# FFN block: earlier weight preparation for the first unit, in-place weight combinations, spare weight buffers for two opening products, and a later per-unit finish step

A Trainium2 kernel in Tile, reviewed for correctness before it was run.

## The reference

~~~python
import math
import jax, jax.numpy as jnp
from jax import lax
import numpy as np
D_MODEL = 1024
BATCH = 1
SEQ = 1024
DEPTH = 2
MIX_W = D_MODEL
SSD_HEAD_DIM = 64
SSD_INNER = MIX_W // 2
SSD_HEADS = SSD_INNER // SSD_HEAD_DIM
SSD_GROUPS = 2
SSD_HPG = SSD_HEADS // SSD_GROUPS
SSD_STATE = 128
SSD_CONV_K = 4
SSD_CHUNK = 256
SSD_CONV_CH = SSD_INNER + 2 * SSD_GROUPS * SSD_STATE
SSD_PROJ_W = SSD_INNER + SSD_CONV_CH + SSD_HEADS
POOL_W = MIX_W // 4
POOL_WINDOWS = (2, 4, 8, 16)
POOL_GROUPS = len(POOL_WINDOWS)
POOL_CH = POOL_W // POOL_GROUPS
ATT_HEAD_DIM = 64
ATT_W = MIX_W - SSD_INNER - POOL_W
ATT_HEADS = ATT_W // ATT_HEAD_DIM
ATT_PATTERNS = ((128, 1), (512, 4), (2048, 16))
ATT_BLOCK = 128
ROT_DIM = ATT_HEAD_DIM // 4
ROPE_THETA = 500000.0
IN_W = SSD_PROJ_W + POOL_W + 3 * ATT_W
FFN_DIM = 2816
FFN_CONV_K = 3
NORM_EPS = 1e-6
kernel_name = "hybrid_ssd_pool_dilated_attn_trunk"
F32 = jnp.float32
def rmsnorm(x, g):
    xf = x.astype(F32)
    y = xf * lax.rsqrt(jnp.mean(xf * xf, axis=-1, keepdims=True) + NORM_EPS)
    return (y * g.astype(F32)).astype(x.dtype)
def causal_dwconv(x, w, b):
    k, ch = w.shape
    y = lax.conv_general_dilated(x, w.astype(x.dtype)[:, None, :], window_strides=(1,),
                                 padding=[(k - 1, 0)], dimension_numbers=("NWC", "WIO", "NWC"),
                                 feature_group_count=ch)
    return y + b.astype(x.dtype)
def ssd_chunked(xs, da, bm, cm):
    b, s, g, j, p = xs.shape
    n = bm.shape[-1]
    pad = (-s) % SSD_CHUNK
    sp = s + pad
    nc = sp // SSD_CHUNK
    q = SSD_CHUNK
    xs = jnp.pad(xs, ((0, 0), (0, pad), (0, 0), (0, 0), (0, 0))).reshape(b, nc, q, g, j, p)
    da = jnp.pad(da, ((0, 0), (0, pad), (0, 0), (0, 0))).reshape(b, nc, q, g, j)
    bm = jnp.pad(bm, ((0, 0), (0, pad), (0, 0), (0, 0))).reshape(b, nc, q, g, n)
    cm = jnp.pad(cm, ((0, 0), (0, pad), (0, 0), (0, 0))).reshape(b, nc, q, g, n)
    a_cum = jnp.cumsum(da, axis=2)
    acs = jnp.moveaxis(a_cum, 2, -1)
    seg = acs[..., :, None] - acs[..., None, :]
    causal = jnp.tril(jnp.ones((q, q), dtype=bool))
    lmat = jnp.exp(jnp.where(causal, seg, -jnp.inf))
    cb = jnp.einsum("bclgn,bcsgn->bcgls", cm, bm)
    y_diag = jnp.einsum("bcgjls,bcsgjp->bclgjp", cb[:, :, :, None] * lmat, xs)
    decay_states = jnp.exp(a_cum[:, :, -1:] - a_cum)
    states = jnp.einsum("bclgn,bclgj,bclgjp->bcgjpn", bm, decay_states, xs)
    chunk_decay = jnp.exp(a_cum[:, :, -1])
    def step(h, inp):
        st, dec = inp
        return h * dec[..., None, None] + st, h
    h0 = jnp.zeros((b, g, j, p, n), xs.dtype)
    _, h_in = lax.scan(step, h0, (jnp.moveaxis(states, 1, 0), jnp.moveaxis(chunk_decay, 1, 0)))
    h_in = jnp.moveaxis(h_in, 0, 1)
    y_off = jnp.einsum("bclgn,bcgjpn,bclgj->bclgjp", cm, h_in, jnp.exp(a_cum))
    return (y_diag + y_off).reshape(b, sp, g, j, p)[:, :s]
def ssd_mixer(p_in, conv_w, conv_b, dt_bias, a_log, d_skip, norm_g):
    b, s, _ = p_in.shape
    z = p_in[..., :SSD_INNER].astype(F32)
    xbc = p_in[..., SSD_INNER:SSD_INNER + SSD_CONV_CH]
    dt = p_in[..., SSD_INNER + SSD_CONV_CH:].astype(F32)
    xbc = jax.nn.silu(causal_dwconv(xbc, conv_w, conv_b)).astype(F32)
    xs = xbc[..., :SSD_INNER].reshape(b, s, SSD_GROUPS, SSD_HPG, SSD_HEAD_DIM)
    bm = xbc[..., SSD_INNER:SSD_INNER + SSD_GROUPS * SSD_STATE].reshape(b, s, SSD_GROUPS, SSD_STATE)
    cm = xbc[..., SSD_INNER + SSD_GROUPS * SSD_STATE:].reshape(b, s, SSD_GROUPS, SSD_STATE)
    dt = jax.nn.softplus(dt + dt_bias.astype(F32)).reshape(b, s, SSD_GROUPS, SSD_HPG)
    a = -jnp.exp(a_log.astype(F32)).reshape(SSD_GROUPS, SSD_HPG)
    y = ssd_chunked(xs * dt[..., None], dt * a, bm, cm)
    y = y + d_skip.astype(F32).reshape(SSD_GROUPS, SSD_HPG, 1) * xs
    y = y.reshape(b, s, SSD_GROUPS, SSD_HPG * SSD_HEAD_DIM) * jax.nn.silu(z).reshape(b, s, SSD_GROUPS, -1)
    y = y * lax.rsqrt(jnp.mean(y * y, axis=-1, keepdims=True) + NORM_EPS)
    y = y * norm_g.astype(F32).reshape(SSD_GROUPS, -1)
    return y.reshape(b, s, SSD_INNER)
def pool_mixer(u, pool_w, pool_scale):
    b, s, _ = u.shape
    u = u.astype(F32).reshape(b, s, POOL_GROUPS, POOL_CH)
    cs = jnp.cumsum(u, axis=1)
    outs = []
    for gi, w in enumerate(POOL_WINDOWS):
        cg = cs[:, :, gi]
        lag = jnp.pad(cg, ((0, 0), (w, 0), (0, 0)))[:, :s]
        cnt = jnp.minimum(jnp.arange(1, s + 1), w).astype(F32)[None, :, None]
        outs.append((cg - lag) / cnt)
    pooled = jnp.stack(outs, axis=2)
    y = jnp.einsum("bsgc,gcd->bsgd", pooled - u, pool_w.astype(F32))
    return y.reshape(b, s, POOL_W) * pool_scale.astype(F32)
def partial_rope(t, cos, sin):
    half = ROT_DIM // 2
    t1, t2 = t[..., :half], t[..., half:ROT_DIM]
    c, s = cos[:, :, None], sin[:, :, None]
    return jnp.concatenate([t1 * c - t2 * s, t2 * c + t1 * s, t[..., ROT_DIM:]], axis=-1)
def dilated_branch(q, k, v, window, dilation):
    b, s, h, e = q.shape
    L = s // dilation
    steps = window // dilation
    n_prev = -(-steps // ATT_BLOCK)
    nb = -(-L // ATT_BLOCK)
    lp = nb * ATT_BLOCK
    def strided(t):
        t = t.reshape(b, L, dilation, h, e).transpose(0, 2, 3, 1, 4)
        t = jnp.pad(t, ((0, 0), (0, 0), (0, 0), (0, lp - L), (0, 0)))
        return t.reshape(b, dilation, h, nb, ATT_BLOCK, e)
    def band(t):
        tp = jnp.pad(t, ((0, 0), (0, 0), (0, 0), (n_prev, 0), (0, 0), (0, 0)))
        return jnp.concatenate([tp[:, :, :, j:j + nb] for j in range(n_prev + 1)], axis=4)
    qb, kb, vb = strided(q), strided(k), strided(v)
    kband, vband = band(kb), band(vb)
    sc = jnp.einsum("bdhnqe,bdhnke->bdhnqk", qb, kband) * (e ** -0.5)
    qi = jnp.arange(ATT_BLOCK)[:, None] + n_prev * ATT_BLOCK
    kj = jnp.arange((n_prev + 1) * ATT_BLOCK)[None, :]
    rel = qi - kj
    kpos = jnp.arange(nb)[:, None, None] * ATT_BLOCK + kj[None] - n_prev * ATT_BLOCK
    valid = (rel >= 0) & (rel <= steps) & (kpos >= 0)
    sc = jnp.where(valid, sc, -jnp.inf)
    m = jnp.max(sc, axis=-1, keepdims=True)
    p = jnp.exp(sc - m)
    l = jnp.sum(p, axis=-1)
    o = jnp.einsum("bdhnqk,bdhnke->bdhnqe", p, vband) / l[..., None]
    lse = m[..., 0] + jnp.log(l)
    o = o.reshape(b, dilation, h, lp, e)[:, :, :, :L].transpose(0, 3, 1, 2, 4).reshape(b, s, h, e)
    lse = lse.reshape(b, dilation, h, lp)[..., :L].transpose(0, 3, 1, 2).reshape(b, s, h)
    return o, lse
def dilated_attention(qkv, cos, sin):
    b, s, _ = qkv.shape
    qkv = qkv.astype(F32)
    q = partial_rope(qkv[..., :ATT_W].reshape(b, s, ATT_HEADS, ATT_HEAD_DIM), cos, sin)
    k = partial_rope(qkv[..., ATT_W:2 * ATT_W].reshape(b, s, ATT_HEADS, ATT_HEAD_DIM), cos, sin)
    v = qkv[..., 2 * ATT_W:].reshape(b, s, ATT_HEADS, ATT_HEAD_DIM)
    outs, lses = [], []
    for window, dilation in ATT_PATTERNS:
        o, lse = dilated_branch(q, k, v, window, dilation)
        outs.append(o)
        lses.append(lse)
    wts = jax.nn.softmax(jnp.stack(lses, axis=0), axis=0)
    o = jnp.einsum("rbsh,rbshe->bshe", wts, jnp.stack(outs, axis=0))
    return o.reshape(b, s, ATT_W)
def conv_ffn(h, up, conv_w, conv_b, down):
    hid = causal_dwconv(h @ up, conv_w, conv_b)
    g, u = jnp.split(hid, 2, axis=-1)
    return (jax.nn.silu(g) * u) @ down
def setup_inputs(seed: int = 0) -> dict:
    key = jax.random.key(seed)
    ks = jax.random.split(key, 24)
    nrm = lambda k, shape, scale: jax.random.normal(k, shape, F32) * scale
    dt = jnp.exp(jax.random.uniform(ks[9], (DEPTH, SSD_HEADS), F32) * (math.log(0.1) - math.log(0.001))
                 + math.log(0.001))
    return {
        "x": nrm(ks[0], (BATCH, SEQ, D_MODEL), 1.0),
        "c": nrm(ks[1], (BATCH, D_MODEL), 1.0),
        "positions": (jax.random.randint(ks[2], (BATCH, 1), 0, 1024, jnp.int32)
                      + jnp.arange(SEQ, dtype=jnp.int32)[None, :]),
        "ada_w": nrm(ks[3], (DEPTH, D_MODEL, 6 * D_MODEL), 0.5 * D_MODEL ** -0.5),
        "ada_b": nrm(ks[4], (DEPTH, 6 * D_MODEL), 0.02),
        "norm1_g": 1.0 + nrm(ks[5], (DEPTH, D_MODEL), 0.02),
        "w_in": nrm(ks[6], (DEPTH, D_MODEL, IN_W), D_MODEL ** -0.5),
        "ssd_conv_w": nrm(ks[7], (DEPTH, SSD_CONV_K, SSD_CONV_CH), SSD_CONV_K ** -0.5),
        "ssd_conv_b": nrm(ks[8], (DEPTH, SSD_CONV_CH), 0.02),
        "ssd_dt_bias": dt + jnp.log(-jnp.expm1(-dt)),
        "ssd_a_log": jnp.log(jax.random.uniform(ks[10], (DEPTH, SSD_HEADS), F32, 1.0, 16.0)),
        "ssd_d": 1.0 + nrm(ks[11], (DEPTH, SSD_HEADS), 0.02),
        "ssd_norm_g": 1.0 + nrm(ks[12], (DEPTH, SSD_INNER), 0.02),
        "pool_w": nrm(ks[13], (DEPTH, POOL_GROUPS, POOL_CH, POOL_CH), POOL_CH ** -0.5),
        "pool_scale": 1.0 + nrm(ks[14], (DEPTH, POOL_W), 0.02),
        "w_out": nrm(ks[15], (DEPTH, MIX_W, D_MODEL), MIX_W ** -0.5),
        "norm2_g": 1.0 + nrm(ks[16], (DEPTH, D_MODEL), 0.02),
        "ffn_up": nrm(ks[17], (DEPTH, D_MODEL, 2 * FFN_DIM), D_MODEL ** -0.5),
        "ffn_conv_w": nrm(ks[18], (DEPTH, FFN_CONV_K, 2 * FFN_DIM), FFN_CONV_K ** -0.5),
        "ffn_conv_b": nrm(ks[19], (DEPTH, 2 * FFN_DIM), 0.02),
        "ffn_down": nrm(ks[20], (DEPTH, FFN_DIM, D_MODEL), FFN_DIM ** -0.5),
        "final_g": 1.0 + nrm(ks[21], (D_MODEL,), 0.02),
    }
def reference(x, c, positions, ada_w, ada_b, norm1_g, w_in, ssd_conv_w, ssd_conv_b, ssd_dt_bias,
              ssd_a_log, ssd_d, ssd_norm_g, pool_w, pool_scale, w_out, norm2_g, ffn_up, ffn_conv_w,
              ffn_conv_b, ffn_down, final_g):
    inv_freq = ROPE_THETA ** (-jnp.arange(0, ROT_DIM, 2, dtype=F32) / ROT_DIM)
    ang = positions.astype(F32)[..., None] * inv_freq
    cos, sin = jnp.cos(ang), jnp.sin(ang)
    c_act = jax.nn.silu(c)
    a0 = SSD_PROJ_W
    a1 = SSD_PROJ_W + POOL_W
    for i in range(DEPTH):
        mod = (c_act @ ada_w[i] + ada_b[i])[:, None, :]
        sh1, sc1, g1, sh2, sc2, g2 = jnp.split(mod, 6, axis=-1)
        h = rmsnorm(x, norm1_g[i]) * (1.0 + sc1) + sh1
        proj = h @ w_in[i]
        y_ssd = ssd_mixer(proj[..., :a0], ssd_conv_w[i], ssd_conv_b[i], ssd_dt_bias[i],
                          ssd_a_log[i], ssd_d[i], ssd_norm_g[i])
        y_pool = pool_mixer(proj[..., a0:a1], pool_w[i], pool_scale[i])
        y_att = dilated_attention(proj[..., a1:], cos, sin)
        mix = jnp.concatenate([y_ssd, y_pool, y_att], axis=-1).astype(x.dtype)
        x = x + g2.dtype.type(1) * g1 * (mix @ w_out[i]) if False else x + g1 * (mix @ w_out[i])
        h = rmsnorm(x, norm2_g[i]) * (1.0 + sc2) + sh2
        x = x + g2 * conv_ffn(h, ffn_up[i], ffn_conv_w[i], ffn_conv_b[i], ffn_down[i])
    return rmsnorm(x, final_g)
_drawn_inputs = setup_inputs
def setup_inputs(seed=0):
    import zlib
    import numpy as np
    out = dict(_drawn_inputs(seed))
    spreads = {}
    factors = {'norm1_g': 5.718,
     'ssd_conv_b': 29.745,
     'ssd_d': 64.0,
     'ssd_norm_g': 48.961,
     'pool_scale': 8.0,
     'norm2_g': 6.903,
     'ffn_conv_b': 7.22,
     'final_g': 7.428}
    for name, (base, spread) in spreads.items():
        noise = np.random.default_rng([zlib.crc32(name.encode()), seed]).standard_normal(out[name].shape)
        drawn = base * np.exp(spread * noise) if base else spread * noise
        out[name] = __import__('jax').numpy.asarray(drawn.astype(out[name].dtype))
    for name, factor in factors.items():
        out[name] = (out[name] * factor).astype(out[name].dtype)
    return out
~~~

## The kernel before

This version passed the check below.

Parts that the change does not touch are left out, as marked.

~~~python
import math
from contextlib import ExitStack
import concourse.bass as bass
import concourse.tile as tile
from concourse import mybir
from concourse._compat import with_exitstack
F32 = mybir.dt.float32
F32R = mybir.dt.float32r
I32 = mybir.dt.int32
AF = mybir.ActivationFunctionType
ALU = mybir.AluOpType
PSUM = bass.MemoryType.PSUM
T = 1024
D = 1024
L = 2
EPS = 1e-6
NFF = 22
GROUPS = (4, 4, 4, 4, 2, 4)
ORDER = ("a1 A1 B0 a1 A1 C0 a3 A1 a2 A2 X0 A2 a3 A1 a1 X1 A1 a2 b1 z0 b2 s1 A1 B1 A1 b1 s1 b2 s1 A1 s1 b2 z1 "
         "s1 A1 b1 s3 b4 C1 A2 s1 A1 X3 A1 X2 A3 u0 m1 t1 A2 m1 t1 A1 t1 u1 A1 z2 p0 p1 o t1 z3 t2 x q1 t2 y "
         "q3 n1 v0 q3 n1 q1 v1")
START = "x0 x1 c0 h0 w0 S0 S1 C0 R0 R1 H0 X0 M0 c1 h1 w1 C1 H1 N1"
WP4 = 8 * 132
CUTS = ((0, 512, 1024), (0, 512, 1024), (0, 512, 768, 1024))
_COLS = [("n1g", 8), ("n2g", 8), ("adab", 48), ("cw", 32), ("cb", 8), ("sng", 4), ("psc", 2),
         ("dsk", 4), ("dtb", 8), ("alog", 8)]
_OFF = {}
# ... lines 28 to 31 left out
NPAR = _n
CH_B = (4, 8)
CH_C = (5, 9)
CH_XS = (6, 7, 10, 11)
CH_Z = (12, 13, 14, 15)
CH_U = (16, 17)
@with_exitstack
def tile_trunk(ctx, tc, xT_d, c_d, ck_d, adas_d, pos_d, par_d, pff_d, fg_d, adaw_d, win_d, wv_d, poolw_d, wout_d, up_d, down2_d, down_d,
# ... lines 40 to 44 left out
    const = ctx.enter_context(tc.tile_pool(name="const", bufs=1))
    hp = ctx.enter_context(tc.tile_pool(name="hp", bufs=16))
    iop = ctx.enter_context(tc.tile_pool(name="iop", bufs=16))
    p4p = ctx.enter_context(tc.tile_pool(name="p4p", bufs=3))
    p2p = ctx.enter_context(tc.tile_pool(name="p2p", bufs=3))
    rawp = ctx.enter_context(tc.tile_pool(name="rawp", bufs=2))
    whp = ctx.enter_context(tc.tile_pool(name="whp", bufs=4))
    wlp = ctx.enter_context(tc.tile_pool(name="wlp", bufs=4))
    smp = ctx.enter_context(tc.tile_pool(name="smp", bufs=2))
    psA = ctx.enter_context(tc.tile_pool(name="psA", bufs=2, space=PSUM))
    psB = ctx.enter_context(tc.tile_pool(name="psB", bufs=4, space=PSUM))
    drp = ctx.enter_context(tc.tile_pool(name="drp", bufs=1, space=bass.MemoryType.DRAM))
    nosync = mybir.DependencyInfo(mybir.DependencyClass.NoSync, mybir.DependencyReason.DATA)
    def after(ins, dep, info=nosync):
        if dep is not None:
            tc.add_manual_dep(ins.ins, dep.ins.name, info, reason="order of the phases")
        return ins
    def ht(name):
        return hp.tile([128, T], F32R, tag="h", name=name)
    def io(name, dt=F32):
        return iop.tile([128, T], dt, tag="io", name=name)
    def p4(name, dt=F32, n=T):
        return p4p.tile([128, WP4], dt, tag="p4", name=name)[:, 0:n]
    def p2(name, tag, bufs):
        return p2p.tile([128, 512], F32, tag=tag, name=name, bufs=bufs)
    def pa(name):
        return psA.tile([128, T], F32, tag="pa", name=name)
    def pb(name, tag):
        return psB.tile([128, 512], F32, tag=tag, name=name, bufs=2 if tag == "ps" else 1)
    def sm(name, n, tag=None, bufs=None):
        return smp.tile([128, n], F32, tag=tag or name, name=name, bufs=bufs or 1)
    HALF = (slice(0, 512), slice(512, 1024))
    PARTS = [[slice(a, b) for a, b in zip(p, p[1:])] for p in CUTS]
    ident = const.tile([128, 128], F32, name="ident")
    tri = const.tile([128, 128], F32, name="tri")
    ones = const.tile([128, 128], F32, name="ones")
    neg = const.tile([128, 512], F32, name="neg")
    crow = const.tile([128, 40], F32, name="crow")
    fg = const.tile([128, 8], F32, name="fg")
    eps = const.tile([128, 1], F32, name="eps")
    cact = const.tile([128, D], F32, name="cact")
    ccol = const.tile([128, 8], F32, name="ccol")
    par = [const.tile([128, NPAR], F32, name=f"par{l}") for l in range(L)]
    mod = [const.tile([128, 48], F32, name=f"mod{l}") for l in range(L)]
    mod2 = const.tile([128, 8], F32, name="mod2")
    acol = [const.tile([128, 16], F32, name=f"acol{l}") for l in range(L)]
# ... lines 91 to 102 left out
    def ada_col(l, j, take=None):
        for i in range(2):
            r = take("araw") if take else rawp.tile([128, 528], F32, tag="raw", name="araw")[:, 0:512]
# ... lines 106 to 119 left out
    def wcast(raw, n):
        hi = whp.tile([128, 528], F32R, tag="wh", name="whi")
        lo = wlp.tile([128, 528], F32R, tag="wl", name="wlo")
# ... lines 123 to 127 left out
    def vweights(l):
        return wload(wv_d[l, 0], 528) + wload(wv_d[l, 1], 528)
    def table(dep):
        return after(nc.scalar.preload_act_table_set("natural_log_exp_and_others"), dep)
    def rstd_from(ss_ps, n, out, tmp, tab):
# ... lines 133 to 136 left out
        dve.scalar_tensor_tensor(out, tmp, 1.5, out, ALU.add, ALU.mult)
    def square_add(acc, t, first, eng=dve):
        if first:
            return act.activation(acc, t, AF.Square)
# ... lines 141 to 185 left out
    def proj_half(w, ps, hi, lo, hf):
        gemm(ps[:, HALF[hf]], w, hi, lo, HALF[hf], range(8))
    def proj(src, hi, lo, name, begun=None):
        if begun:
            w, ps = begun
# ... lines 191 to 195 left out
    def wspare(raw, p4s):
# ... lines 197 to 199 left out
        else:
            hi, lo = [p2p.tile([128, 512], F32R, tag="th", name="wkeep", bufs=2)[:] for _ in range(2)]
# ... lines 202 to 204 left out
    def wraw(src, n):
        raw = rawp.tile([128, 528], F32, tag="raw", name="wraw")
# ... lines 207 to 283 left out
    posi = smp.tile([128, 64], I32, tag="dtsp", name="posi", bufs=1)
    nc.scalar.dma_start(posi, pos_d)
    trig_d = drp.tile([2, 8, 2, T], F32, name="trig_d")
    rope_d = drp.tile([128, T], F32, name="rope_d")
    nc.scalar.dma_start(tri, cmask_d[0, :, 128:256])
    nc.scalar.dma_start(neg, cmask_d[1, :, 0:512])
    nc.scalar.dma_start(fg, fg_d)
    nc.scalar.dma_start(par[1], par_d[1])
    x_d = drp.tile([8, 128, T], F32, name="x_d")
    def rope_table(dep):
# ... lines 294 to 299 left out
        MAGIC = 1.5 * 2.0 ** 23
        dve.tensor_scalar(kk_, ang, 1.0 / (2 * math.pi), MAGIC, op0=ALU.mult, op1=ALU.add)
        dve.tensor_scalar(kk_, kk_, MAGIC, None, op0=ALU.subtract)
        C1 = 6.28125
        C2 = 0.0019350051879882812
# ... lines 305 to 308 left out
        PI_ = 3.1415925
        dve.tensor_scalar(rr, rr, PI_, -PI_, op0=ALU.min, op1=ALU.max)
        after(act.activation(trig[:, 1, :], rr, AF.Sin), dep)
        dve.tensor_scalar(trig[:, 2, :], trig[:, 1, :], -1.0, None, op0=ALU.mult)
        dve.tensor_scalar(kk_, rr, math.pi / 2, -2 * math.pi, op0=ALU.is_gt, op1=ALU.mult)
# ... lines 314 to 316 left out
        for i, s, t in ((0, 0, 0), (0, 1, 0), (1, 0, 2), (1, 1, 1)):
            nc.gpsimd.dma_start(trig_d[i, :, s].rearrange("f (a t) -> f a t", t=64), trig[:, t, :])
    def mixer_start(l, hi, lo, wv):
        vs = [io(f"V{i}")[:].rearrange("p (b n) -> p b n", n=256) for i in range(2)]
        return {"l": l, "h": (hi, lo), "w": wv, "V": vs, "dt": sm("dtt", 64)}
    def vproj(st, blocks, tags):
# ... lines 323 to 330 left out
        for k in range(8):
            wh, wl = st["w"][k // 2]
            o = (k % 2) * 264
            for ps, b in zip(tiles, blocks):
                hc = hi[k][:, b * 128:(b + 1) * 128]
                lc = lo[k][:, b * 128:(b + 1) * 128]
                mm(ps, hc, wh[:, o:o + 264], start=k == 0, stop=False)
                mm(ps, hc, wl[:, o:o + 264], start=False, stop=False)
                mm(ps, lc, wh[:, o:o + 264], start=False, stop=k == 7)
        for ps, b in zip(tiles, blocks):
            r = act.copy(st["V"][b // 4][:, b % 4, :], ps[:, 0:256])
            dve.tensor_tensor(st["dt"][:, b * 8:b * 8 + 8], ps[:, 256:264], P(st["l"], "dtb", 0, 8), op=ALU.add)
        return r
    def layer(l, hi, lo, end, st):
        nonlocal x
        cwh = sm("cwh", 40)
        dve.tensor_scalar(cwh, par[l][:, _OFF["cw"]:_OFF["cw"] + 40], 0.5, None, op0=ALU.mult)
# ... lines 348 to 354 left out
        def rope(j):
            R = p4("R")
            at = [(qk[2 * j + i][48:80], 32 * i) for i in range(2)]
            for t, p in at:
                nc.gpsimd.dma_start(R[p:p + 32], t)
                for i in range(2):
                    nc.gpsimd.dma_start(R[64 + p + i:96 + p:2], t[1 - i::2])
            dve.tensor_tensor(R, R, rt, op=ALU.mult)
            dve.tensor_tensor(R[0:64], R[0:64], R[64:128], op=ALU.add)
            for t, p in at:
                nc.gpsimd.dma_start(t, R[p:p + 32])
        if l == 0:
            st = mixer_start(l, hi, lo, wv0)
            rope_table(vproj(st, range(8), ("pa", "pa", "ps", "ps", "pt", "po")))
        rt = io("rt")
        if l == 0:
            for i in range(2):
                for g in range(4):
                    p = 64 * i + 16 * g
                    nc.gpsimd.dma_start(rt[p:p + 16], trig_d[i].rearrange("f s t -> (f s) t"))
            nc.gpsimd.dma_start(rope_d, rt)
        else:
            nc.gpsimd.dma_start(rt, rope_d)
        qkproj(0)
        qkproj(1)
# ... lines 380 to 386 left out
        VX = io("VX")
        vx = VX[:].rearrange("p (r n) -> p r n", r=4)
        v_d = drp.tile([T, 256], F32, name=f"v_d{l}")
# ... lines 390 to 394 left out
        def vdiag(j):
            VY = io("VY")
            vy = VY[:].rearrange("p (i r n) -> p i r n", i=2, r=4)
            for hh in range(2):
                pr = slice(64 * hh, 64 * hh + 64)
                nc.gpsimd.memset(vy[pr, :, :, 64 - 64 * hh:128 - 64 * hh], 0.0)
                for i in range(2):
                    src = v_d[512 * i * (1 - hh):512 * i * (1 - hh) + 256].rearrange("(q r) n -> q r n", r=4)
# ... lines 403 to 414 left out
        dve.tensor_scalar(u2, u2, -1.0, None, op0=ALU.add)
        dve.tensor_tensor(u1, u1, u2, op=ALU.subtract)
        dve.tensor_tensor(u1, u1, rc, op=ALU.mult)
        dve.tensor_tensor(dtsp, dtsp, u1, op=ALU.add)
# ... lines 419 to 424 left out
        aps = pb("acsps", "pt")
        mm(aps[:, 0:64], tri, da, start=True, stop=True)
        mm(aps[:, 64:128], ones, da, start=True, stop=True)
        acs = sm("acs", 64)
        dve.tensor_copy(acs, aps[:, 0:64])
        cdec = sm("cdec", 64)
        act.activation(cdec, aps[:, 64:128], AF.Exp)
        dts = sm("dts", 64, tag="u1")
        dve.tensor_tensor(dts, aps[:, 64:128], acs, op=ALU.subtract)
        act.activation(dts, dts, AF.Exp)
        acs3 = acs[:].rearrange("p (b h) -> p b h", h=8)
        acs_d = drp.tile([8, 2, 512], F32, name=f"acs_d{l}")
        for hf in range(2):
# ... lines 438 to 441 left out
            act.copy(at[0:8], tp[0:8])
            nc.gpsimd.dma_start(acs_d[hf * 4:hf * 4 + 4].rearrange("c g (h t) -> (g h) c t", h=4),
                                at[0:8].rearrange("h (c t) -> h c t", c=4))
        dt3 = dtsp[:].rearrange("p (b h) -> p b h", h=8)
        ds3 = dts[:].rearrange("p (b h) -> p b h", h=8)
        cd3 = cdec[:].rearrange("p (b h) -> p b h", h=8)
        def stack(j):
# ... lines 449 to 453 left out
            for h in range(2):
# ... lines 455 to 457 left out
                act.copy(qq[h][b], q[a])
                dve.tensor_tensor(kk[h][b], k[a], kk[h][a].bitcast(F32), op=ALU.subtract)
                for c in (a, b):
                    dve.tensor_tensor(ql[h][c], q[a], qq[h][c].bitcast(F32), op=ALU.subtract)
            return qq, kk, ql
        def softmax(S, spans, stats, P):
            nm = sm("nm", 4, bufs=3)
            for c, (a, b, m, mx, ls) in enumerate(spans):
                dve.tensor_tensor_reduce(P[:, a:b], S[:, a:b], neg[:, m:m + b - a], 1.0, -3e38, ALU.add, ALU.max, mx)
            nv = nm[:, 0:len(spans)]
            dve.tensor_scalar(nv if len(stats.shape) == 2 else nv.rearrange("p (t h) -> p t h", h=2), stats, -0.125, None,
                              op0=ALU.mult)
            for c, (a, b, m, mx, ls) in enumerate(spans):
                act.activation(P[:, a:b], P[:, a:b], AF.Exp, bias=nm[:, c:c + 1], scale=0.125, accum_out=ls)
        def attention(j):
            qq, kk, ql = stack(j)
            vy = vdiag(j)
            OF, OT, OL = p4("OF", n=WP4), p4("OT", n=WP4), p4("OL", n=WP4)
# ... lines 476 to 481 left out
            for r in range(4):
                S = pb("S", "ps")
                P = p2("P", "pm", 2)
                spans = []
                for t, (o, n) in enumerate(((0, 64), (128, 192))):
                    for hh in range(2):
                        a = o + n * hh
                        mm(S[:, a:a + n], qc[hh][:, t, r, :], kc[hh][:, r, 0:n], start=True, stop=False)
                        mm(S[:, a:a + n], lc[hh][:, t, r, :], kc[hh][:, r, 0:n], start=False, stop=True)
                        spans.append((a, a + n, 256 + 64 * t, of[:, r, t, 128 + hh:129 + hh], of[:, r, t, 130 + hh:131 + hh]))
                softmax(S, spans, of[:, r, :, 128:130], P)
                tp = pb("PTp", "pt")
                for c, b in enumerate((0, 256, 128, 384)):
                    nc.tensor.transpose(tp[:, c * 128:c * 128 + 128], P[:, b:b + 128], ident)
                PT = p2("PT", "pt", 2)
                act.copy(PT, tp)
                O = pb("O", "po")
                mm(O[:, 0:128], PT[:, 0:128], vy[:, 0, r, :], start=True, stop=True)
                mm(O[:, 128:256], PT[:, 128:256], vy[:, 1, r, :], start=True, stop=False)
                for hh in range(2):
                    c = (2 * j + hh) * 64
# ... lines 503 to 506 left out
            o_d = drp.tile([T, 132], F32, name=f"o_d{l}{j}")
# ... lines 508 to 510 left out
            for i in range(8):
                k0, n = max(i - 1, 0) * 128, min(i + 1, 2) * 128
                qs = slice(i * 128, i * 128 + 128)
                S = pb("S", "ps")
                P = p2("P", "pm", 2)
                spans = []
                for hh in range(2):
                    a = n * hh
                    mm(S[:, a:a + n], qq[hh][:, qs], kk[hh][:, k0:k0 + n], start=True, stop=False)
                    mm(S[:, a:a + n], ql[hh][:, qs], kk[hh][:, k0:k0 + n], start=False, stop=True)
                    spans.append((a, a + n, 256 - n, ol[:, i, 128 + hh:129 + hh], ol[:, i, 130 + hh:131 + hh]))
                softmax(S, spans, ol[:, i, 128:130], P)
# ... lines 523 to 525 left out
                PT = p2("PT", "pt", 2)
                act.copy(PT[:, 0:2 * n], tp[:, 0:2 * n])
                O = pb("O", "po")
# ... lines 529 to 537 left out
            M = sm("M", 16).rearrange("p (b h) -> p b h", h=2)
            W = sm("W", 32).rearrange("p (i b h) -> p i b h", i=2, h=2)
            Z = sm("Z", 32).rearrange("p (i b h) -> p i b h", i=2, h=2)
            parts = (ol, ot)
            dve.tensor_tensor(M, ol[:, :, 128:130], ot[:, :, 128:130], op=ALU.max)
            for i, o in enumerate(parts):
                dve.tensor_tensor(W[:, i], o[:, :, 128:130], M, op=ALU.subtract)
            act.activation(W, W, AF.Exp, scale=0.125)
            for i, o in enumerate(parts):
                dve.tensor_tensor(Z[:, i], o[:, :, 130:132], W[:, i], op=ALU.mult)
            dve.tensor_tensor(M, Z[:, 0], Z[:, 1], op=ALU.add)
            dve.reciprocal(M, M)
            for i, o in enumerate(parts):
                dve.tensor_tensor(W[:, i], W[:, i], M, op=ALU.mult)
                ov = o[:, :, 0:128].rearrange("p b (h e) -> p b h e", h=2)
                dve.tensor_tensor(ov, ov, W[:, i].unsqueeze(3).to_broadcast([128, 8, 2, 64]), op=ALU.mult)
            oT[j] = io(f"oT{j}")
            for hf in range(2):
# ... lines 556 to 558 left out
                for b in range(4):
                    nc.tensor.transpose(tp[:, b * 128:(b + 1) * 128], ol[:, 4 * hf + b, 0:128], ident)
                act.copy(oT[j][:, HALF[hf]], tp)
        def convsilu(ch, cc, name):
            ps = proj(win_d[l, ch], hi, lo, name)
# ... lines 564 to 568 left out
            for hf in range(2):
                th = p2("th", "th", 2)
                act.activation(th, acc[:, HALF[hf]], AF.Tanh)
                dve.scalar_tensor_tensor(acc[:, HALF[hf]], th, 1.0, acc[:, HALF[hf]], ALU.add, ALU.mult)
            return acc
        def zsilu(j):
            ps = proj(win_d[l, CH_Z[j]], hi, lo, f"z{j}")
            z = io(f"z{j}")
            for hf in range(2):
                hs = HALF[hf]
                th = p2("th", "th", 2)
                act.activation(th, ps[:, hs], AF.Tanh, scale=0.5)
                dve.scalar_tensor_tensor(z[:, hs], th, 1.0, ps[:, hs], ALU.add, ALU.mult)
            return z
        def ssd_chunk(g, c, Bt, Ct, xs, H):
            cs = slice(c * 128, (c + 1) * 128)
            h4 = slice(g * 4, g * 4 + 4)
            pr = pb("pr", "ps")
            mm(pr[:, 0:128], Bt[:, cs], Ct[:, cs], start=True, stop=True)
            nc.tensor.transpose(pr[:, 128:256], Bt[:, cs], ident)
            for j in range(2):
                nc.tensor.transpose(pr[:, 256 + j * 128:384 + j * 128], xs[j][:, cs], ident)
            cb = smp.tile([128, 256], F32, tag="cb", name="cb", bufs=2)
            dve.tensor_tensor(cb[:, 0:128], pr[:, 0:128], tri, op=ALU.mult)
            act.copy(cb[:, 128:256], pr[:, 128:256])
            xd = smp.tile([128, 2, 4, 64], F32, tag="xd", name="xd", bufs=2)
            p4h = pr[:, 256:512].rearrange("p (h e) -> p h e", h=4)
            dve.tensor_tensor(xd[:, 0], p4h, dt3[:, c, h4].unsqueeze(2).to_broadcast([128, 4, 64]), op=ALU.mult)
            bc = smp.tile([128, 512], F32, tag="bc", name="bc", bufs=2)
            nc.gpsimd.dma_start(bc, acs_d[c, g:g + 1].to_broadcast([128, 512]))
            bc4 = bc[:].rearrange("p (j h n) -> p j h n", j=2, h=2)
            E = p2("E", "nr", 2)
# ... lines 601 to 613 left out
            if c < 7:
                dve.tensor_tensor(xd[:, 1], xd[:, 0], ds3[:, c, h4].unsqueeze(2).to_broadcast([128, 4, 64]), op=ALU.mult)
                st = pb("st", "pt")
                mm(st[:, 0:256], cb[:, 128:256], xd[:, 1].rearrange("p h e -> p (h e)"), start=True, stop=True)
                Hn = smp.tile([128, 256], F32, tag="H", name=f"H{g}", bufs=2)
                if c == 0:
# ... lines 620 to 626 left out
            for h in range(4):
                p0 = 64 * (h % 2)
                mm(Yp[p0:p0 + 64, (h // 2) * 128:(h // 2) * 128 + 128], xd[:, 0, h, :],
                             Lm[:, h * 128:(h + 1) * 128], start=True, stop=True)
            if c > 0:
                for j in range(2):
                    mm(Yp[:, 256 + j * 128:384 + j * 128], H[:, j * 128:(j + 1) * 128], Ct[:, cs], start=True, stop=True)
            yo = Yp[:, 0:256]
            if c > 0:
# ... lines 636 to 642 left out
        def ssd_norm(g):
            Y = xs[2 * g:2 * g + 2]
            for j in range(2):
                dve.scalar_tensor_tensor(Y[j], Y[j], 0.5, z[g * 2 + j], ALU.mult, ALU.mult)
            for hf in range(2):
                hs = HALF[hf]
                acc = p2("acc", "nr", 2)[:]
                for j in range(2):
# ... lines 651 to 655 left out
        def split(src, h_, l_, halves=(0, 1)):
            for hf in halves:
                act.copy(h_[:, HALF[hf]], src[:, HALF[hf]])
                dve.tensor_tensor(l_[:, HALF[hf]], src[:, HALF[hf]], h_[:, HALF[hf]].bitcast(F32), op=ALU.subtract)
            return h_, l_
        def pool_in(cc):
# ... lines 662 to 665 left out
        def pool(cc, u):
# ... lines 667 to 676 left out
            else:
                s = dbl(s, 2, 0)
                s = dbl(s, 4, 0)
                res = [(s, 0), (dbl(s, 8, 64), 64)]
            for gi, (r, p0) in enumerate(res):
                w = (2, 4, 8, 16)[cc * 2 + gi]
                pp = slice(p0, p0 + 64)
                if gi == 0:
                    pd = p4("pd")
                dve.scalar_tensor_tensor(pd[pp], r[pp], 1.0 / w, u[pp], ALU.mult, ALU.subtract)
                e = sm("early", 16)
                dve.tensor_tensor(e[pp], r[pp, 0:16], crow[pp, 8 + cc * 16:24 + cc * 16], op=ALU.mult)
                dve.tensor_tensor(pd[pp, 0:16], e[pp], u[pp, 0:16], op=ALU.subtract)
            h_, l_ = ht("plh"), ht("pll")
            pw = p2("pw", "th", 2)[:, 0:128]
            nc.scalar.dma_start(pw, poolw_d[l, cc])
            for hf in range(2):
                pp_ = pb("plp", "pt")
                mm(pp_, pw, pd[:, HALF[hf]], start=True, stop=True)
                sc = P(l, "psc", cc)
                act.activation(h_[:, HALF[hf]], pp_, AF.Identity, scale=sc)
                dve.scalar_tensor_tensor(l_[:, HALF[hf]], pp_, sc, h_[:, HALF[hf]].bitcast(F32), ALU.mult, ALU.subtract)
            return h_, l_
        todo = [p * 8 + k for p in (2, 4, 3) for k in range(8)] if l == 0 else []
        oT = [None, None]
        Bt, Ct, xs, z, us = [None] * 2, [None] * 2, [None] * 4, [None] * 4, [None] * 2
        def ssd(g):
            H = None
            for c in range(8):
                H = ssd_chunk(g, c, Bt[g], Ct[g], xs[2 * g:2 * g + 2], H)
# ... lines 707 to 724 left out
        for t in ORDER.split():
            if t[0] in "BCXzu":
                project(t)
            elif t[0] == "A":
                for _ in range(int(t[1:])):
                    if todo:
                        ada_col(0, todo.pop(0))
            elif t[0] in steps:
                take(steps[t[0]], int(t[1:]))
# ... lines 734 to 751 left out
    def ffn(l, ys, end):
        nonlocal x
        xf_d = drp.tile([8, 128, T], F32, name=f"xf_d{l}")
        act_d = [drp.tile([128, T], F32, name=f"act_d{l}_{f}") for f in range(NFF)]
        H0, H1 = HALF
        dsh = sm("dsh", 4)
        dve.tensor_tensor(dsh, mod[l][:, 28:32], mod[l][:, 24:28], op=ALU.subtract)
        acol2 = lambda k: acol[l][:, 8 + k:9 + k]
        sh2 = lambda k: mod[l][:, 24 + k:25 + k]
        ops = {n: [None] * 4 for n in ("B11", "B21", "B22", "T1", "T2", "T3", "T4")}
        ring = [0]
        def wr(name, dt=F32):
            ring[0] += 1
            t = ("pm", "pt", "th", "xd", "bc")[ring[0] % 5]
            return (smp if t in ("xd", "bc") else p2p).tile([128, 512], dt, tag=t, name=name, bufs=2)[:]
# ... lines 767 to 770 left out
        def first_half(k, hs, rs):
            t = x[k][:, hs]
            dve.scalar_tensor_tensor(t, t, acol2(k), rs, ALU.mult, ALU.mult)
            n = "B11" if k < 4 else "B21"
            h_, l_ = ops[n][k % 4] = both(ht(n))
            act.activation(h_, t, AF.Identity, bias=sh2(k))
            dve.scalar_tensor_tensor(l_, t, sh2(k), h_.bitcast(F32), ALU.add, ALU.subtract)
        def hl(h_, l_, raw):
            act.copy(h_, raw)
            dve.tensor_tensor(l_, raw, h_.bitcast(F32), op=ALU.subtract)
        def others(rs):
            for k in range(8):
                t = x[k][:, H1]
                dve.scalar_tensor_tensor(t, t, acol2(k), rs, ALU.mult, ALU.mult)
                if k < 4:
                    nc.gpsimd.tensor_tensor(x[k][:, H0], t, x[k][:, H0], op=ALU.subtract)
            t2 = [r[:, h] for r in (p4("T2"), p4("T2")) for h in HALF]
            for j in range(4):
                dve.scalar_tensor_tensor(t2[j], x[j + 4][:, H1], sh2(j + 4), x[j][:, H0], ALU.add, ALU.subtract)
                h24, l24 = ht("T24h"), ht("T24l")
                ops["T2"][j], ops["T4"][j] = zip(both(h24), both(l24))
                hl(*ops["T2"][j], t2[j])
            yield "T2"
            for j in range(4):
                h13, l13 = io("T13h", F32R), io("T13l", F32R)
                ops["T1"][j], ops["T3"][j] = zip(both(h13), both(l13))
                hl(*ops["T1"][j], x[j][:, H0])
            yield "T1"
            for j in range(4):
                t12 = x[j][:, H1]
                dve.scalar_tensor_tensor(t12, x[j + 4][:, H1], dsh[:, j:j + 1], t12, ALU.add, ALU.subtract)
                hl(*ops["T3"][j], t12)
            yield "T3"
            for j in range(4):
                t21 = x[j + 4][:, H0]
                dve.scalar_tensor_tensor(t21, t21, sh2(j + 4), t2[j], ALU.add, ALU.subtract)
                hl(*ops["T4"][j], t21)
            yield "T4"
            for j in range(4):
                t22 = x[j + 4][:, H1]
                h_, l_ = ops["B22"][j] = both(io("B22", F32R))
                act.activation(h_, t22, AF.Identity, bias=sh2(j + 4))
                dve.scalar_tensor_tensor(l_, t22, sh2(j + 4), h_.bitcast(F32), ALU.add, ALU.subtract)
            yield "B22"
        steps, made = [], {"B11", "B21"}
        def second_half(hs, rs):
            steps.append(others(rs))
        def product(ps, raw, name, first, dep=None):
            while name not in made:
                made.add(next(steps[0]))
            wh, wl = wcast(raw, 512)
            for k in range(4):
                c = slice(k * 128, k * 128 + 128)
                h_, l_ = ops[name][k]
                after(mm(ps, wh[:, c], h_, start=first and k == 0, stop=False, skip_group_check=not first), dep)
                mm(ps, wh[:, c], l_, start=False, stop=False, skip_group_check=not first)
                mm(ps, wl[:, c], h_, start=False, stop=k == 3, skip_group_check=not first)
        pas = []
        def chain(f):
            if f % 2 == 0:
                pas.append(pa("px"))
            return pas[-1][:, HALF[f % 2]]
        units = {}
        class Unit:
            pass
        def up_w(name, c, i):
            t = wr(name)
            nc.sync.dma_start(t, up_d[l, c, :, HALF[i]])
            return t
        def begin():
            for i, (f, second) in enumerate(((0, 0), (0, 1), (1, 0), (1, 1), (2, 0), (3, 0), (2, 1))):
                raw = wraw(up_d[l, f, :, HALF[second]], 512)
                if not second:
                    units[f] = Unit()
                    units[f].X = chain(f)
                    product(units[f].X, raw, "B11", True, spread_last[0] if i == 2 else None)
                else:
                    units[f].V1 = pb("pv", ("ps", "ps", "po")[f])
                    product(units[f].V1, raw, "B21", True)
            prepare(0)
        gt = nc.gpsimd.tensor_tensor
        def prepare(f):
            u = units.setdefault(f, Unit())
            u.A11, u.S3, u.A22 = up_w("A11", f, 0), up_w("A21", NFF + f, 0), up_w("A22", NFF + f, 1)
            u.S1, u.S2 = wr("S1"), wr("S2")
            gt(u.S1, u.S3, u.A22, op=ALU.add)
            gt(u.S2, u.S1, u.A11, op=ALU.subtract)
            gt(u.S3, u.A11, u.S3, op=ALU.subtract)
        def evict(t, ps):
            with tc.high_priority():
                act.copy(t, ps)
            return t
        def add(t, ps, s):
            with tc.high_priority():
                dve.tensor_tensor(t, ps, s, op=ALU.add)
        def unit(f):
            if f:
                p = units[f - 1]
            if f < NFF:
                if f:
                    prepare(f)
                u = units[f]
                begun = hasattr(u, "X")
                A12, S4 = up_w("A12", f, 1), wr("S4")
                gt(S4, A12, u.S2, op=ALU.subtract)
                u.S4 = S4
                if not begun:
                    u.X = chain(f)
                    product(u.X, u.A11, "B11", True)
                s1 = evict(p2("s1", "nh", 3), u.X)
            if f:
                product(p.X, p.A22, "T4", False)
                evict(p.U[:, H0], p.X)
            if f < NFF:
                product(u.X, u.S2, "T2", False)
                u.U2 = evict(p2("U2", "nr", 2), u.X)
            last = f == NFF - 1
            if last:
                u.V1 = pb("pv", ("ps", "po")[f % 2])
                product(u.V1, A12, "B21", True)
            if f:
                product(p.V, p.S4, "B22", False)
                add(p.G[:, H1], p.V, p.U2)
            if f == NFF:
                return
            u.V = pb("pv", ("pt", "ps", "ps", "pt")[f] if f < 4 else ("ps", "pt")[f % 2])
            if f == 0:
                product(u.V, u.S1, "T1", True)
            product(u.X, u.S3, "T3", False)
            U3 = evict(p2("U3", "nh", 3), u.X)
            if not hasattr(u, "V1"):
                u.V1 = pb("pv", ("ps", "po")[f % 2])
                product(u.V1, A12, "B21", True)
            u.G, u.U = io("G"), io("U")
            add(u.G[:, H0], u.V1, s1)
            if f:
                product(u.V, u.S1, "T1", True)
            add(u.U[:, H1], u.V, U3)
        def conv(t, cc, name):
            acc = p4(name)
            act.activation(acc, t, AF.Identity, bias=pff[:, 132 + cc:133 + cc], scale=pff[:, 88 + cc:89 + cc])
            for s in (1, 2):
                dve.scalar_tensor_tensor(acc[:, s:T], t[:, 0:T - s], pff[:, (2 - s) * 44 + cc:(2 - s) * 44 + cc + 1],
                                         acc[:, s:T], ALU.mult, ALU.add)
            return acc
        pff = sm("pff", 176)
        nc.scalar.dma_start(pff, pff_d[l])
        accum_last(wout_d[l, 1], ys, 16, l, None, PARTS[0], first_half, begin, second_half, store)
        todo = [(0, 40 + k) for k in range(8)] + [(1, p * 8 + k) for p in (1, 0, 2, 4, 3, 5) for k in range(8)] if l == 0 else []
        def ada(n, take=None):
            for _ in range(n):
                if todo:
                    ada_col(*todo.pop(0), take)
        def acts(fs, pool):
            out = []
            for f in fs:
                h_, l_ = pool("ah"), pool("al")
                for hs in HALF:
                    raw = wr("raw")
                    nc.sync.dma_start(raw, act_d[f][:, hs])
                    act.copy(h_[:, hs], raw)
                    dve.tensor_tensor(l_[:, hs], raw, h_[:, hs].bitcast(F32), op=ALU.subtract)
                out.append((h_, l_))
            return out
        for f in range(NFF + 1):
            if f == NFF:
                m0 = acts(range(GROUPS[0]), ht)
            unit(f)
            if f:
                p = units.pop(f - 1)
                g = conv(p.G, f - 1, "fg")
                u = conv(p.U, NFF + f - 1, "fu")
                si = act.activation(g, g, AF.Silu)
                dve.tensor_tensor(g, g, u, op=ALU.mult)
                nc.sync.dma_start(act_d[f - 1], g)
            if f > 6 and f % 2:
                ada(1)
        x = []
        for k in range(8):
            x.append(io(f"xd{l}_{k}"))
            nc.scalar.dma_start(x[k], xf_d[k])
        f0 = 0
        for g, n in enumerate(GROUPS):
            fs = range(f0, f0 + n)
            f0 += n
            if g == len(GROUPS) - 1:
                accum_last(down_d[l, g - 1], acts(fs, lambda m: io(m, F32R)), 40, l, si, *end)
            else:
                m = acts(fs, ht) if g else m0
                for i, _ in enumerate(accum_group(down_d[l, g] if n == 4 else down2_d[l], m, 40, l)):
                    ada(1 + (n > 2 and i % 2), wr)
    cnt_ = [0]
    def accum(ps, n, hs, gcol, l):
        dve.scalar_tensor_tensor(x[n][:, hs], ps, mod[l][:, gcol + n:gcol + n + 1], x[n][:, hs],
                                 ALU.mult, ALU.add)
    def acc_ps():
        cnt_[0] += 1
        return pb("dn", ("ps", "ps", "po")[cnt_[0] % 3])
    def wquad(src, n, kept, m=4):
        raw = wraw(src[n], m * 128)
        return wspare(raw, n < 7) if kept and n > 3 else cols(*wcast(raw, m * 128), m)
    def accum_group(src, m, gcol, l):
        mh, ml = zip(*m)
        for n in range(8):
            w = wquad(src, n, False, len(m))
            ps = pa("dq")
            for hs in HALF:
                gemm(ps[:, hs], w, mh, ml, hs, range(len(m)))
            dve.scalar_tensor_tensor(x[n], ps, mod[l][:, gcol + n:gcol + n + 1], x[n], ALU.mult, ALU.add)
            yield
    def accum_last(src, m, gcol, l, dep, parts, then, early, rest=None, store=None):
        mh, ml = zip(*m)
        tab = table(dep)
        w, done = [], None
        for hs in parts:
            acc = p2("acc", "nr", 2)[:, 0:hs.stop - hs.start]
            for n in range(8):
                if not done:
                    w.append(wquad(src, n, True))
                elif early:
                    then(n, *done)
# ... lines 992 to 994 left out
                if store:
                    store(n, hs)
                square_add(acc, x[n][:, hs], n == 0, nc.gpsimd if rest and n < 7 else dve)
                if done and not early:
                    then(n, *done)
# ... lines 1000 to 1007 left out
    def final(k, hs, rs):
        t = x[k][:, hs]
        dve.scalar_tensor_tensor(t, t, fg[:, k:k + 1], rs, ALU.mult, ALU.mult)
        nc.sync.dma_start(out_d[k, :, hs], t)
    st = {}
    for l in range(L):
        if l + 1 < L:
# ... lines 1015 to 1019 left out
            def first_mixer():
# ... lines 1021 to 1023 left out
                for ch in range(2):
                    w = [c for i in range(2) for c in wspare(wraw(win_d[n, ch, :, HALF[i]], 512), ch + i < 2)]
                    nst[ch] = (w, pa("qk0"))
                    proj_half(*nst[ch], *nxt, 0)
# ... lines 1028 to 1033 left out
_OUT = "out_dram"
# ... lines 1035 to 1059 left out
def layout(i):
# ... lines 1061 to 1068 left out
    o["pos"] = con(np.tile(a["positions"].reshape(16, 64), (8, 1)))
# ... lines 1070 to 1085 left out
    o["pff"] = con(np.stack([np.concatenate([col(a["ffn_conv_w"][l], 132), col(a["ffn_conv_b"][l], 44)], 1) for l in range(L)]))
    o["fg"] = con(col(a["final_g"], 8))
    o["adaw"] = con(a["ada_w"].reshape(L, D, 48, 128).transpose(0, 2, 3, 1))
    w = a["w_in"]
# ... lines 1090 to 1092 left out
    rot = np.concatenate([np.arange(16, 64), pair, 64 + pair, np.arange(80, 128)])
    cols = np.concatenate([s + (rot if i < 4 else np.arange(128)) for i, s in enumerate(st)])
    kn = lambda m, n: m.reshape(L, 8, 128, n, 128).transpose(0, 3, 2, 1, 4)
    o["win"] = con(kn(w[:, :, cols], 18)).reshape(L, 18, 128, 1024)
# ... lines 1097 to 1111 left out
def kernel(**inputs):
# ... lines 1113 to 1116 left out
    for name, v in layout(inputs).items():
        arrays[f"in_{name}"] = v
        args.append(nc.dram_tensor(f"in_{name}", v.shape, mybir.dt.from_np(v.dtype), kind="ExternalInput").ap())
    args.append(nc.dram_tensor(_OUT, (8, 128, T), F32, kind="ExternalOutput").ap())
# ... lines 1121 to 1126 left out
~~~

## The change

The change takes weight preparation off the critical path at the start of the Strassen-style FFN. `prepare(0)` now runs before the output projection's `accum_last`, so its loads and combinations overlap that phase. Two opening products take their split weights from the rotating `wr` ring instead of the `wh`/`wl` pools, and units whose A11 or A12 product is issued in `begin` build S2 and S4 in place. The convolution and gating of a unit move into `finish`, called one unit later in the middle of `unit`, so the matmul stream is not held up by them.

~~~diff
--- before.py
+++ after.py
@@ -814,12 +814,12 @@
             yield "B22"
         steps, made = [], {"B11", "B21"}
         def second_half(hs, rs):
             steps.append(others(rs))
-        def product(ps, raw, name, first, dep=None):
+        def product(ps, raw, name, first, dep=None, w=None):
             while name not in made:
                 made.add(next(steps[0]))
-            wh, wl = wcast(raw, 512)
+            wh, wl = w or wcast(raw, 512)
             for k in range(4):
                 c = slice(k * 128, k * 128 + 128)
                 h_, l_ = ops[name][k]
                 after(mm(ps, wh[:, c], h_, start=first and k == 0, stop=False, skip_group_check=not first), dep)
@@ -836,27 +836,34 @@
         def up_w(name, c, i):
             t = wr(name)
             nc.sync.dma_start(t, up_d[l, c, :, HALF[i]])
             return t
+        FIRST = ((0, 0), (0, 1), (1, 0), (1, 1), (2, 0), (3, 0), (2, 1))
         def begin():
-            for i, (f, second) in enumerate(((0, 0), (0, 1), (1, 0), (1, 1), (2, 0), (3, 0), (2, 1))):
-                raw = wraw(up_d[l, f, :, HALF[second]], 512)
+            for i, (f, second) in enumerate(FIRST):
+                raw, w = wraw(up_d[l, f, :, HALF[second]], 512), None
+                if i in (4, 5):
+                    w = wr("wkeep", F32R), wr("wkeep", F32R)
+                    hl(*w, raw)
                 if not second:
-                    units[f] = Unit()
-                    units[f].X = chain(f)
-                    product(units[f].X, raw, "B11", True, spread_last[0] if i == 2 else None)
+                    units.setdefault(f, Unit()).X = chain(f)
+                    product(units[f].X, raw, "B11", True, spread_last[0] if i == 3 else None, w)
                 else:
                     units[f].V1 = pb("pv", ("ps", "ps", "po")[f])
-                    product(units[f].V1, raw, "B21", True)
-            prepare(0)
-        gt = nc.gpsimd.tensor_tensor
+                    product(units[f].V1, raw, "B21", True, spread_last[0] if i == 3 else None, w)
         def prepare(f):
             u = units.setdefault(f, Unit())
+            begun = any(g == f for g, _ in FIRST)
+            op = dve.tensor_tensor if f == 1 else nc.gpsimd.tensor_tensor
             u.A11, u.S3, u.A22 = up_w("A11", f, 0), up_w("A21", NFF + f, 0), up_w("A22", NFF + f, 1)
-            u.S1, u.S2 = wr("S1"), wr("S2")
-            gt(u.S1, u.S3, u.A22, op=ALU.add)
-            gt(u.S2, u.S1, u.A11, op=ALU.subtract)
-            gt(u.S3, u.A11, u.S3, op=ALU.subtract)
+            u.S1 = wr("S1")
+            u.S2 = u.A11 if begun else wr("S2")
+            op(u.S1, u.S3, u.A22, op=ALU.add)
+            op(u.S3, u.A11, u.S3, op=ALU.subtract)
+            op(u.S2, u.S1, u.A11, op=ALU.subtract)
+            u.A12 = up_w("A12", f, 1)
+            u.S4 = u.A12 if (f, 1) in FIRST else wr("S4")
+            op(u.S4, u.A12, u.S2, op=ALU.subtract)
         def evict(t, ps):
             with tc.high_priority():
                 act.copy(t, ps)
             return t
@@ -870,11 +877,8 @@
                 if f:
                     prepare(f)
                 u = units[f]
                 begun = hasattr(u, "X")
-                A12, S4 = up_w("A12", f, 1), wr("S4")
-                gt(S4, A12, u.S2, op=ALU.subtract)
-                u.S4 = S4
                 if not begun:
                     u.X = chain(f)
                     product(u.X, u.A11, "B11", True)
                 s1 = evict(p2("s1", "nh", 3), u.X)
@@ -886,12 +890,14 @@
                 u.U2 = evict(p2("U2", "nr", 2), u.X)
             last = f == NFF - 1
             if last:
                 u.V1 = pb("pv", ("ps", "po")[f % 2])
-                product(u.V1, A12, "B21", True)
+                product(u.V1, u.A12, "B21", True)
             if f:
                 product(p.V, p.S4, "B22", False)
                 add(p.G[:, H1], p.V, p.U2)
+            if f > 1:
+                finish(f - 2)
             if f == NFF:
                 return
             u.V = pb("pv", ("pt", "ps", "ps", "pt")[f] if f < 4 else ("ps", "pt")[f % 2])
             if f == 0:
@@ -899,9 +905,9 @@
             product(u.X, u.S3, "T3", False)
             U3 = evict(p2("U3", "nh", 3), u.X)
             if not hasattr(u, "V1"):
                 u.V1 = pb("pv", ("ps", "po")[f % 2])
-                product(u.V1, A12, "B21", True)
+                product(u.V1, u.A12, "B21", True)
             u.G, u.U = io("G"), io("U")
             add(u.G[:, H0], u.V1, s1)
             if f:
                 product(u.V, u.S1, "T1", True)
@@ -914,8 +920,9 @@
                                          acc[:, s:T], ALU.mult, ALU.add)
             return acc
         pff = sm("pff", 176)
         nc.scalar.dma_start(pff, pff_d[l])
+        prepare(0)
         accum_last(wout_d[l, 1], ys, 16, l, None, PARTS[0], first_half, begin, second_half, store)
         todo = [(0, 40 + k) for k in range(8)] + [(1, p * 8 + k) for p in (1, 0, 2, 4, 3, 5) for k in range(8)] if l == 0 else []
         def ada(n, take=None):
             for _ in range(n):
@@ -931,21 +938,24 @@
                     act.copy(h_[:, hs], raw)
                     dve.tensor_tensor(l_[:, hs], raw, h_[:, hs].bitcast(F32), op=ALU.subtract)
                 out.append((h_, l_))
             return out
+        si = None
+        def finish(f):
+            nonlocal si
+            p = units.pop(f)
+            g = conv(p.G, f, "fg")
+            u = conv(p.U, NFF + f, "fu")
+            si = act.activation(g, g, AF.Silu)
+            dve.tensor_tensor(g, g, u, op=ALU.mult)
+            nc.sync.dma_start(act_d[f], g)
         for f in range(NFF + 1):
             if f == NFF:
                 m0 = acts(range(GROUPS[0]), ht)
             unit(f)
-            if f:
-                p = units.pop(f - 1)
-                g = conv(p.G, f - 1, "fg")
-                u = conv(p.U, NFF + f - 1, "fu")
-                si = act.activation(g, g, AF.Silu)
-                dve.tensor_tensor(g, g, u, op=ALU.mult)
-                nc.sync.dma_start(act_d[f - 1], g)
             if f > 6 and f % 2:
                 ada(1)
+        finish(NFF - 1)
         x = []
         for k in range(8):
             x.append(io(f"xd{l}_{k}"))
             nc.scalar.dma_start(x[k], xf_d[k])
~~~

## The check

The check is the build for the chip, then a run in the instruction-level simulator with its race detector on. The run must end, and the outputs must be finite and agree with the reference within bounds. The ways it can end:

A. it passes
B. a data race: two accesses to the same memory (SBUF, PSUM or DRAM) that nothing orders, a PSUM bank conflict among them
C. a semaphore race: a wait that different increments can meet, or an increment or clear that is not ordered with a wait and can change what the wait sees
D. deadlock or hang: instructions wait on each other for ever, whether the build finds the cycle, the simulator stops, or the run times out
E. NaN or inf turns up in an output or on the way
F. wrong values: finite, but they differ from the reference by more than the check allows
G. a read of memory that was never written or still holds another tile's data, or an access out of bounds
H. the build refuses the kernel: no space, an operand or instruction that the hardware rules do not allow, or a check of the builder such as low-precision accumulation
I. the chip stops the program with an error

## The review, before the run

**In-place combinations: safe.** S3 is now formed before S2, so `op(u.S3, u.A11, u.S3)` still sees the original A11. Only then does S2 overwrite A11. `begun` is true for f = 0..3, exactly the units that get `X` in `begin`, so `product(u.X, u.A11, "B11", True)` never reads an overwritten A11. S4 overwrites A12 only for f = 0, 1, 2, which get `V1` in `begin`. Unit 3 gets its own S4 and still uses A12.

**Finish: safe.** At unit f, G and U of f-2 are complete: their last halves were written in unit f-1. `finish(0)` to `finish(20)` run inside `unit`, and `finish(21)` after the loop. `io` peaks at 8 (T13) + 4 (B22) + 4 (G, U) = 16. `finish(f-2)` precedes the allocation of G for f, so the peak is as before. `si` is bound before `finish` and read after it.

**Names and order: safe.** `units`, `FIRST` and `prepare` exist before the early call, and `setdefault` keeps unit 0's fields. PSUM tags for X, V and V1 are unchanged.

**Ring slots after `begin`: safe by themselves.** Indices 6 to 9 (`wkeep`) land in pt, th, xd, bc. `prepare(1)` takes pm, pt, th, xd, bc. Each reuse waits on a tile consumed earlier in code order.

**Least trust: the early `prepare(0)` and tag "th".** The ring increments first, so `prepare(0)` takes A11 = "pt", A21/S3 = "th", A22 = "xd", S1 = "bc", A12 = "pm". S3 therefore holds one of two "th" slots from before `accum_last`. Its last readers are in the `wcast` of `product(u.X, u.S3, "T3", False)` in `unit(0)`, after `accum_last`.

`accum_last` keeps eight weights across both parts. n = 0..3 fill the four `wh`/`wl` slots. n = 4..6 call `wspare(raw, n < 7)` with p4s true, matching the three p4 slots. n = 7 goes to the `else`: `p2p.tile([128, 512], F32R, tag="th", name="wkeep", bufs=2)` twice. That needs both "th" slots, so three tiles must be live in two slots. Tiles of one tag are first written in code order, so S3's load comes first, w[7]'s high part takes the second slot, and its low part waits for S3.

Can S3 be released early by reordering its `wcast`?
- In tag "wh" the order is four kept weights, five from `begin` (i = 0, 1, 2, 3, 6), then S2, S1, S3. S3's split is the twelfth tile in four slots, so eight of the eleven before it must be released.
- At least two of those eight belong to `begin`'s products, which need `ops["B11"]` and `ops["B21"]`.
- Those operands come from `first_half`, which needs the rstd of the first part.
- That rstd sums squares over all n, including x[7], whose GEMM needs w[7]'s low part.

The cycle closes: w[7] low → S3 release → `wh` slot → B11/B21 product → rstd → w[7] low. The old version called `prepare(0)` at the end of `begin`, where A21 simply waited for w[7] to finish.

**Lesser doubts.** `hl(*w, raw)` needs `wraw` to return a 512-wide view; that line is not shown. The `spread_last` dependency moves from i = 2 to i = 3 and is ordering only. Numerics are the same sums and splits.

Chances: A 9%, B 3%, C 1%, D 77%, E 1%, F 2%, G 2%, H 5%, I 0%.

Forecast: D

## The result

The version deadlocked.

~~~text
DeadlockException: Deadlock detected!
Tile pff_13347 (needed by I-13348, InstDMACopy from kernel.py::923) is waiting for a slot of tag 'pff' (without tag= or offset=, a tile's tag is its name) of pool 'smp' (bufs=1); all of that tag's slots are held by pff_3913.
Tile A11_4706 (needed by I-4707, InstDMACopy from kernel.py::838) is waiting for a slot of tag 'pm' of pool 'p2p' (bufs=2); all of that tag's slots are held by A11_4576, A12_3925.
Tile wkeep_4096 (needed by I-4098, InstTensorTensor from kernel.py::203) is waiting for a slot of tag 'th' of pool 'p2p' (bufs=2); all of that tag's slots are held by A21_3917, wkeep_4095.
Tile dn_4180 (needed by I-4181, InstMatmult from kernel.py::179) is waiting for a slot of tag 'po' of pool 'psB' (bufs=1); all of that tag's slots are held by dn_4099.
Tile wraw_4399 (needed by I-4400, InstDMACopy from kernel.py::207) is waiting for a slot of tag 'raw' of pool 'rawp' (bufs=2); all of that tag's slots are held by wraw_4093, wraw_4380.
Tile whi_4383 (needed by I-4385, InstTensorCopy from kernel.py::123) is waiting for a slot of tag 'wh' of pool 'whp' (bufs=4); all of that tag's slots are held by whi_3978, whi_4327, whi_4346, whi_4364.
If the tiles on a line above must be live at the same time, raise bufs= for their tag or give some of them another tag.
  line 1131, in kernel: with tile.TileContext(nc) as tc:
~~~

## The repair

A later version passed the same check. Against the failing version:

~~~diff
--- before.py
+++ after.py
@@ -756,19 +756,19 @@
         H0, H1 = HALF
         dsh = sm("dsh", 4)
         dve.tensor_tensor(dsh, mod[l][:, 28:32], mod[l][:, 24:28], op=ALU.subtract)
         acol2 = lambda k: acol[l][:, 8 + k:9 + k]
         sh2 = lambda k: mod[l][:, 24 + k:25 + k]
         ops = {n: [None] * 4 for n in ("B11", "B21", "B22", "T1", "T2", "T3", "T4")}
         ring = [0]
         def wr(name, dt=F32):
             ring[0] += 1
-            t = ("pm", "pt", "th", "xd", "bc")[ring[0] % 5]
+            t = ("pm", "pt", "xd", "bc", "th")[(ring[0] - 1) // 2 % 5]
             return (smp if t in ("xd", "bc") else p2p).tile([128, 512], dt, tag=t, name=name, bufs=2)[:]
         def both(t):
             return t[:, H0], t[:, H1]
         def store(k, hs):
             nc.scalar.dma_start(xf_d[k, :, hs], x[k][:, hs])
         def first_half(k, hs, rs):
             t = x[k][:, hs]
             dve.scalar_tensor_tensor(t, t, acol2(k), rs, ALU.mult, ALU.mult)
             n = "B11" if k < 4 else "B21"
~~~

## Why

The fault is the new place of `prepare(0)`, before `accum_last(wout_d[l, 1], ...)`, together with the tag that `wr` gives its second tile.

**Which slots the early call takes.** `wr` increments first and indexes `("pm", "pt", "th", "xd", "bc")[ring[0] % 5]`. The five calls in `prepare(0)` give:
- A11: "pt"
- A21: "th"
- A22: "xd"
- S1: "bc"
- A12: "pm"

S2 and S4 are built in place. S3 overwrites A21, so that "th" slot lives until the split in `product(u.X, u.S3, "T3", False)` of `unit(0)`.

**Who comes next on "th".** `accum_last` is traced after `prepare(0)`. For one kept weight it allocates two `wkeep` tiles of tag "th" with `bufs=2`. In code order A21 comes first, then wkeep high, then wkeep low: three live tiles in two slots. The tool prints this: wkeep_4096 waits, and the holders are A21_3917 and wkeep_4095.

**Why A21 is never released.** Tiles of one tag are first written in code order. In "wh" the split of S3 stands behind:
- the four weights kept by `accum_last`;
- the five of `begin` (i = 0, 1, 2, 3, 6);
- S2 and S1.

The report has whi_4383 waiting on whi_3978, whi_4327, whi_4346 and whi_4364.

The three later holders fit the first three products of `begin`. Those need the B11 and B21 operands that `first_half` writes. `first_half` needs the rstd of the first part, which sums over all eight n. The product of the last n cannot finish without wkeep_4096.

whi_3978 is stuck by a second leg. It fits a kept weight whose second-part GEMM, dn_4180, waits for "po". That slot is held by dn_4099, numbered just after wkeep_4096, so it reads as the product of the unfinished weight. Both legs lead back to "th".

**The other lines of the message are consequences.**
- pff_13347 is the next layer's `pff` behind this layer's.
- A11_4706 waits on "pm". One holder is A12_3925, from `prepare(0)`, which S4 overwrites in place and whose last reader is in `unit(1)`.
- wraw_4399 waits on two raw tiles. One of them, wraw_4093, is numbered just before the wkeep pair and fits the raw weight that the blocked subtraction still has to read.

Before the change `prepare(0)` ended `begin`. A21 then followed both wkeep tiles in "th" and merely waited for them.

**The repair.** It replaces one line: `("pm", "pt", "xd", "bc", "th")[(ring[0] - 1) // 2 % 5]`. Calls 1 to 5 now take pm, pm, pt, pt, xd, so `prepare(0)` holds no "th" slot. The first "th" is call 9, a `wkeep` of `begin`, which follows w[7] in code order and can wait for it.

This is a cure: the cycle has lost its edge, and the early preparation stays.

By count, both halves of the line matter. Moving "th" to the end with one tag per call would still put one of five calls on it. Pairing with the old order would put call 5, A12, on it, and A12 is held even longer. The `- 1` only aligns the pairs; without it calls 1 to 5 would also avoid "th". None of these variants was run.

**Not settled.** The left-out lines of `accum_last` and `wspare` hide where rstd is formed and which branch each kept weight takes. The loop trips given to the whi tiles fit the numbers but are not printed.

## On a chip

Nothing reaches the chip, because the slot cycle stops the build. The wait is real in the program's own order, not an over-strict check: three tiles must be live at once in two slots. This rests on the code and the tool message.

## The review in hindsight

The review was right in letter and cause. The deciding step was to count the ring in `prepare(0)` with the increment first, put A21/S3 on "th", and set that against the two `wkeep` tiles of the same tag with `bufs=2`: "three tiles must be live in two slots". The tool names exactly these three.

It then asked whether S3 could be released early. It counted S3's split as the twelfth "wh" tile, behind products that need the rstd. That turned a tight slot into a closed cycle, and the holders whi_4327, whi_4346 and whi_4364 bear it out.

It did not mention the second leg, in which a kept weight's second-part GEMM waits for "po" behind the blocked product. The cycle did not need it. Clearing the in-place S2, S3 and S4 by order of use was also sound: the repaired version keeps those combinations unchanged and passed.

## What to carry to other kernels

When an allocation is moved earlier in code, list every tag it takes and every later tile of those tags up to the moved tile's last reader. If that reader lies beyond a phase that needs all slots of the tag, and cannot run before that phase ends, nothing can release the slot. For a rotating helper, compute the tag of each call from the actual counter, and check pools with a fixed order such as "wh" to see whether the releasing instruction can run sooner. Long-lived tiles taken before such a phase belong on tags of which the phase does not need every slot.
